# A change to a kernel

A Trainium2 kernel in raw Bass. Each change is traced through the code before it is run; then its result is given, and at the end why.

## The inputs

From the reference program:

~~~python
D_MODEL = 1024
BATCH = 1
SEQ = 2048
DEPTH = 1
HEAD_DIM = 64
GLA_HEADS = 4
GLA_DK = 32
GLA_DV = 64
GLA_RANK = 16
GLA_TAU = 16.0
GLA_CHUNK = 64
DSA_HEADS = 4
IDX_HEADS = 8
IDX_DIM = 64
DSA_TOPK_MAX = 256
Q_BLOCK = 128
SWA_HEADS = 8
SWA_KV_HEADS = 2
SWA_GROUP = SWA_HEADS // SWA_KV_HEADS
WINDOW = 128
D_MIX = GLA_HEADS * GLA_DV + DSA_HEADS * HEAD_DIM + SWA_HEADS * HEAD_DIM
REL_BUCKETS = 32
REL_MAX_DIST = 128
BIAS_HEADS = DSA_HEADS + SWA_HEADS
N_GROUPS = 4
EXPERTS_PER_GROUP = 8
N_EXPERTS = N_GROUPS * EXPERTS_PER_GROUP
TOP_K_IN_GROUP = 2
D_EXPERT = 512
EXPERT_BLOCK = 128
PLE_DIM = 256
EPS = 1e-6
IN_SPLITS = (
    GLA_HEADS * GLA_DK, GLA_HEADS * GLA_DK, GLA_HEADS * GLA_DV, GLA_HEADS * GLA_DV, GLA_RANK,
    DSA_HEADS * HEAD_DIM, HEAD_DIM, HEAD_DIM, IDX_HEADS * IDX_DIM, IDX_DIM, IDX_HEADS,
    SWA_HEADS * HEAD_DIM, SWA_KV_HEADS * HEAD_DIM, SWA_KV_HEADS * HEAD_DIM,
)
D_IN = sum(IN_SPLITS)
_drawn_inputs = setup_inputs
def setup_inputs(seed: int = 0) -> dict:
    key = jax.random.key(seed)
    ks = jax.random.split(key, 24)
    f32 = jnp.float32
    def nrm(k, shape, scale):
        return jax.random.normal(k, shape, f32) * scale
    return {
        'x': nrm(ks[0], (BATCH, SEQ, D_MODEL), 1.0),
        'p': nrm(ks[1], (DEPTH, BATCH, SEQ, PLE_DIM), 1.0),
        'rel_bias': nrm(ks[2], (REL_BUCKETS, BIAS_HEADS), 0.5),
        'g_mix': 1.0 + nrm(ks[3], (DEPTH, D_MODEL), 0.05),
        'w_in': nrm(ks[4], (DEPTH, D_MODEL, D_IN), D_MODEL ** -0.5),
        'gla_w_alpha': nrm(ks[5], (DEPTH, GLA_RANK, GLA_HEADS * GLA_DK), GLA_RANK ** -0.5),
        'gla_b_alpha': nrm(ks[6], (DEPTH, GLA_HEADS * GLA_DK), 0.1),
        'gla_g_norm': 1.0 + nrm(ks[7], (DEPTH, GLA_DV), 0.05),
        'swa_sinks': nrm(ks[8], (DEPTH, SWA_HEADS), 0.5),
        'w_out': nrm(ks[9], (DEPTH, D_MIX, D_MODEL), D_MIX ** -0.5),
        'g_ffn': 1.0 + nrm(ks[10], (DEPTH, D_MODEL), 0.05),
        'w_router_group': nrm(ks[11], (DEPTH, D_MODEL, N_GROUPS), D_MODEL ** -0.5),
        'b_router_group': nrm(ks[12], (DEPTH, N_GROUPS), 0.01),
        'w_router_expert': nrm(ks[13], (DEPTH, D_MODEL, N_EXPERTS), D_MODEL ** -0.5),
        'b_router_expert': nrm(ks[14], (DEPTH, N_EXPERTS), 0.01),
        'w_expert_gate': nrm(ks[15], (DEPTH, N_EXPERTS, D_MODEL, D_EXPERT), D_MODEL ** -0.5),
        'w_expert_up': nrm(ks[16], (DEPTH, N_EXPERTS, D_MODEL, D_EXPERT), D_MODEL ** -0.5),
        'w_expert_down': nrm(ks[17], (DEPTH, N_EXPERTS, D_EXPERT, D_MODEL), D_EXPERT ** -0.5),
        'w_ple': nrm(ks[18], (DEPTH, PLE_DIM, D_MODEL), PLE_DIM ** -0.5),
        'g_ple': 1.0 + nrm(ks[19], (DEPTH, D_MODEL), 0.05),
        'w_ple_gate': nrm(ks[20], (DEPTH, D_MODEL, D_MODEL), D_MODEL ** -0.5),
        'g_final': 1.0 + nrm(ks[21], (D_MODEL,), 0.05),
    }
def setup_inputs(seed=0):
    import zlib
    import numpy as np
    out = dict(_drawn_inputs(seed))
    spreads = {}
    factors = {'swa_sinks': 25.567, 'b_router_group': 4.235, 'b_router_expert': 4.846}
    for name, (base, spread) in spreads.items():
        noise = np.random.default_rng([zlib.crc32(name.encode()), seed]).standard_normal(out[name].shape)
        drawn = base * np.exp(spread * noise) if base else spread * noise
        out[name] = __import__('jax').numpy.asarray(drawn.astype(out[name].dtype))
    for name, factor in factors.items():
        out[name] = (out[name] * factor).astype(out[name].dtype)
    return out
~~~

## The kernel

This version passes the check below. Parts that the changes do not touch are left out, as marked.

~~~python
from contextlib import ExitStack
import numpy as np
import concourse.bass as bass
from concourse import mybir
F32 = mybir.dt.float32
BF16 = mybir.dt.bfloat16
F32R = mybir.dt.float32r
I32 = mybir.dt.int32
F16 = mybir.dt.float16
U8 = mybir.dt.uint8
ALU = mybir.AluOpType
ACT = mybir.ActivationFunctionType
AX = mybir.AxisListType.X
ts = bass.ts
P = 128
L = 2048
D = 1024
KD = D // P
NT = L // P
CH = 512
NCH = L // CH
TPC = CH // P
D_IN = 2520
EPS = 1e-6
GH, GK, GV, GR = 4, 32, 64, 16
GLA_TAU = 16.0
GC = 64
AH, HD = 4, 64
IH = 8
TOPK = 256
SH, SKV = 8, 2
WIN = 128
NB_BUCKETS = 32
NG, EPG, NE, FE = 4, 8, 32, 512
BLK = 128
NBLK = L * 2 // BLK + NE
PLE = 256
KP = PLE // P
EARLY = 7
NEG = -1.0e30
C_GQ, C_GK, C_GV, C_GG, C_GA = 0, 128, 256, 512, 768
C_DQ, C_DK, C_DV, C_IQ, C_IK, C_IW = 784, 1040, 1104, 1168, 1680, 1744
C_SQ, C_SK, C_SV = 1752, 2264, 2392
F_GQ, F_GK, F_DQ, F_IQ, F_SQ, F_SK, NFM = 0, 128, 256, 512, 1024, 1536, 1664
T_GV, T_GG, T_SV, T_GA, NTM = 0, 256, 512, 640, 656
NARROW = ((C_DV, 64), (C_IW, 8), (C_SV, 128), (C_GA, 16))
NW = sum(n for _, n in NARROW)
def bucket_ranges():
    def bucket(n):
        if n < NB_BUCKETS // 2:
            return n
        large = NB_BUCKETS // 2 + int(np.log(n / (NB_BUCKETS // 2)) / np.log(128 / (NB_BUCKETS // 2)) * (NB_BUCKETS // 2))
        return min(large, NB_BUCKETS - 1)
    out = []
    for n in range(WIN):
        if out and out[-1][0] == bucket(n):
            out[-1][2] = n
        else:
            out.append([bucket(n), n, n])
    return out
FIRST = [(None, ((C_IK, 64), (C_DK, 64)))] + [(F_IQ + 128 * i, ((C_IQ + 128 * i, 128),)) for i in range(4)]
# ... lines 62 to 77 stand in the diff
def width(j):
    return P * (j + 1)
NEAR = sum(width(j) for j in SCORED if j < MIDDLE)
def chunks(j):
    return [(c, min(c + CH, width(j))) for c in range(0, width(j), CH)]
def scores_of(S_low, S_high, j):
    tile, first = (S_low[0], SCORED[0]) if j < MIDDLE else (S_low[1], MIDDLE) if j < LOW else (S_high, LOW)
    at = sum(width(i) for i in range(first, j))
    return tile[:, at:at + width(j)]
def project_and_select(nc, outer, keep, home, near, x, g_mix, w_in, rel_bias, proj_f, proj_t, mask_dram, bias_rows, ident, ident_ready, layer_in, w_ple, e_dram, e_squares, operands):
    early, body = ExitStack(), ExitStack()
    with body as ctx:
        def sb(name, shape, dt=F32, stack=ctx):
            return stack.enter_context(nc.sbuf_tensor("p1_" + name, shape, dt))
        used = []
        def sem(name):
            used.append(nc.alloc_semaphore("p1_" + name))
            return used[-1]
        NX, NSLOT, NSTAGE, NI = 4, 4, 3, 2
        kA = sb("kA", [P, L], stack=keep)
        small = sb("small", [P, NT, HD + IH], stack=keep)
        S_low = near, sb("S_middle", [P, sum(width(j) for j in range(MIDDLE, LOW))])
        with early:
            xt = sb("xt", [P, NX, D], stack=early)
            w_iq3 = sb("w_iq3", [P, KD, P], stack=early)
            w_tm = sb("w_tm", [P, KD, NW], stack=early)
        S_high = sb("S_high", [P, sum(width(j) for j in range(LOW, NT))])
        kI = sb("kI", [P, L])
        aT = home[:, :].rearrange("p (k t) -> p k t", k=KD)
        ring = sb("ring", [P, NSLOT, KD, P])
        stage = sb("stage", [P, NSTAGE, CH])
        stage_sv = sb("stage_sv", [P, 2, SKV * HD + GR])
        qI = sb("qI", [P, 2, IP, P])
        relu = sb("relu", [P, NRELU, 2, CH])
        above, equal = sb("above", [P, L], U8), sb("equal", [P, L], U8)
        rank = sb("rank", [P, L], F16)
        tri, tri_big = sb("tri", [P, P]), sb("tri_big", [P, P])
        sign_of = sb("sign_of", [P, L], U8)
        hidden_first = sb("hidden_first", [P, 2 * P], U8)
        gain = sb("gain", [P, KD])
        ss, rs = sb("ss", [P, NT]), sb("rs", [P, NT])
        half, eps = sb("half", [P, 1]), sb("eps", [P, 1])
        flip = sb("flip", [P, 8], I32)
        cnt = sb("cnt", [P, 8])
        signs, sums = sb("signs", [P, len(LONE)]), sb("sums", [P, 8])
        ints = sb("ints", [P, 6, 1], I32)
        need = sb("need", [P, 2])
        raw, rows_of = sb("raw", [32 + SH, NB_BUCKETS]), sb("rows", [32 + SH, 384])
        raw_a, raw_s = raw[0:AH, :], raw[32:32 + SH, :]
        rows_a, rows_s = rows_of[0:AH, :], rows_of[32:32 + SH, :]
        psX = ctx.enter_context(nc.psum_tensor("p1_psX", [P, 2, CH], F32))
        psP = ctx.enter_context(nc.psum_tensor("p1_psP", [P, 2, CH], F32))
        psI = ctx.enter_context(nc.psum_tensor("p1_psI", [P, NI, 2, CH], F32))
        lower = psX[:, 0, 0:8].bitcast(I32)
        x_loaded = [sem(f"x_loaded{b}") for b in range(NX)]
        gain_loaded = sem("gain_loaded")
        w_loaded = [sem(f"w_loaded{b}") for b in range(NSLOT)]
        w_iq3_loaded, w_tm_loaded = sem("w_iq3_loaded"), sem("w_tm_loaded")
        raw_loaded, rows_stored = sem("raw_loaded"), sem("rows_stored")
        filled = sem("filled")
        pool_set = sem("pool_set")
        squared, rs_done, x_normed = sem("squared"), sem("rs_done"), sem("x_normed")
        turned, aT_done = sem("turned"), sem("aT_done")
        mm_done, copied, small_done = sem("mm_done"), sem("copied"), sem("small_done")
        stored = [sem(f"stored{b}") for b in range(NSTAGE)]
        sv_stored = [sem(f"sv_stored{b}") for b in range(2)]
        w_ready = sem("w_ready")
        qI_loaded = [sem(f"qI_loaded{b}") for b in range(2)]
        rel_done, relu_done, weighed = sem("rel_done"), sem("relu_done"), sem("weighed")
        half_summed, summed = sem("half_summed"), sem("summed")
        S_masked = sem("S_masked")
        chosen, mask_stored = sem("chosen"), sem("mask_stored")
        settled, told, first_masks = sem("settled"), sem("told"), sem("first_masks")
        step = sem("step")
        flipped = sem("flipped")
        lone_flipped, sensed = sem("lone_flipped"), sem("sensed")
        lone_stored = [sem(f"lone_stored{c}") for c in range(len(LONE))]
        wp = kI[:, :].rearrange("p (k n) -> p k n", k=KP)
        pt = relu[:, 0:2, :, :].rearrange("p b a n -> p (b a n)")[:, 0:EARLY * PLE].rearrange("p (j n) -> p j n", n=PLE)
        def side_of(j):
            if j >= LOW:
                return scores_of(S_low, S_high, SIDE_IN[j]).bitcast(F16)[:, 0:width(j)]
            return relu[:, :, :, :].rearrange("p b a n -> p (b a n)").bitcast(F16)[:, (j - 8) * 3 * CH:(j - 8) * 3 * CH + width(j)]
        pT = relu[:, :, :, :].rearrange("p b a n -> p (b a n)")[:, EARLY * PLE:EARLY * PLE + 2 * PLE].rearrange("p (b k t) -> p b k t", b=2, k=KP)
        freed = [j for j in range(8, LOW) if (j - 8) * 3 * CH * 2 < (EARLY + 2) * PLE * 4]
        assert not set(freed) & set(LONE)
        FREED = max(PICKED.index(j) for j in freed) + 1
        emb = ring[:, :, :, :].rearrange("p s k n -> p s (k n)")
        p_loaded, p_turned, pT_done = sem("p_loaded"), sem("p_turned"), sem("pT_done")
        e_done, e_squared, e_copied = sem("e_done"), sem("e_squared"), sem("e_copied")
        e_stored = [sem(f"e_stored{b}") for b in range(NSLOT)]
        products = []
        for c in range(NCH):
            products += [("f", m, c) for m in range(5)] + [("t", 512, NW, c * TPC + t) for t in range(TPC)]
        FIRST_N = len(products)
        products += [("f", 5 + m, c) for m in range(len(LATER)) for c in range(NCH)]
        products += [("t", h * 256, 256, t) for h in (1, 0) for t in range(NT)]
        tiles = FIRST + LATER
        place = {p[:3] if p[0] == "f" else (p[1], p[3]): i for i, p in enumerate(products)}
        through, n = {}, 0
        for i, p in enumerate(products):
            if (p[0] == "f" and tiles[p[1]][0] is not None) or (p[0] == "t" and p[2] == 256):
                through[i] = n
                n += 1
        STAGED = n
        def stage_free(eng, i):
            n = through[i] - NSTAGE
            if n >= 0:
                eng.wait_ge(stored[n % NSTAGE], 16 * (n // NSTAGE + 1))
        first_rel, n = {}, 0
        for j in SCORED:
            for i in range(IP):
                first_rel[j, i] = n
                n += len(chunks(j))
        NREL = n
        pieces = [(j, i, ci) for j in SCORED for i in range(IP) for ci in range(len(chunks(j)))]
        def ring_slot(m):
            return m if m < 4 else (m - 5) % NSLOT
        w_count, loads = {}, [0] * NSLOT
        for m in range(len(tiles)):
            if m != 4:
                loads[ring_slot(m)] += 16 * len(tiles[m][1])
                w_count[m] = loads[ring_slot(m)]
        first = lambda m, c: ("M", place["f", m, c])
        narrow = lambda t: ("M", place[512, t])
        order = [("Q", 0), ("Q", 1), ("X", 0), first(0, 0), ("X", 1), first(1, 0), ("Q", 2), first(2, 0), first(3, 0), first(4, 0), ("X", 2)]
        order += [narrow(t) for t in range(4)] + [("Q", 3)]
        done = 0
        for i in range(place["f", 0, 1], len(products)):
            if done == first_rel[4, 0] and ("X", 3) not in order:
                order += [("X", 3)]
            there = [j for j in SCORED if place[512, j // TPC * TPC + TPC - 1] + 1 <= i]
            last = first_rel[there[-1], IP - 1] + len(chunks(there[-1])) if there else done
            def behind(part):
                nonlocal done, order
                upto = min(last, done + 2)
                order += part + [("R", r) for r in range(done, upto)]
                done = upto
            if products[i][0] == "f" and done < last:
                behind([("H", i)])
            behind([("M", i)])
        assert done == NREL and [i for k, i in order if k == "M"] == list(range(len(products)))
        order += [("P", 0)]
        for i in range(EARLY):
            order += [("P", i + 1)] * (i + 1 < EARLY) + [("E", i)]
        LAST_R = max(n for n, o in enumerate(order) if o[0] == "R")
        halved = {o for o in order if o[0] == "H"}
        TOLD = [js for js in GROUPS if js[0] >= MIDDLE] + [(j,) for j in LONE]
        late = {j: i for i, j in enumerate(j for js in TOLD for j in js)}
        LATE_PICKS = [j for j in PICKED if j >= MIDDLE and j not in LONE]
        def deal():
            pe_at, pe_done, act_done = 0.0, {}, {}
            next_pe, act_at, pool_at, dve_at = 0, 25.0, 0.0, 0.0
            masked, told_at, out, dve_out = {}, {}, [], []
            ready, sensed_at, next_bit, half_way, ended = {}, {}, {}, {}, set()
            def on_pe(k):
                nonlocal pe_at, next_pe
                while next_pe <= k:
                    kind, i = order[next_pe]
                    if kind == "X":
                        pe_at += 11.0
                    elif kind == "H":
                        pe_at = max(pe_at, act_done.get(("M", i - 2), 0.0)) + 3.45
                    elif kind == "M":
                        p = products[i]
                        pe_at = max(pe_at, act_done.get(("M", i - 2), 0.0)) + (3.45 if ("H", i) in halved else 6.9 if p[0] == "f" else 3.0 if p[2] == NW else 3.5)
                    elif kind == "R":
                        j, _, ci = pieces[i]
                        c0, c1 = chunks(j)[ci]
                        pe_at = max(pe_at, act_done.get(("R", i - NI), 0.0)) + 0.2 + 0.9 * (c1 - c0) / CH
                    elif kind == "P":
                        pe_at = max(pe_at, act_done.get(("P", i - 2), 0.0)) + 0.4
                    elif kind == "E":
                        pe_at = max(pe_at, act_done["P", i], act_done.get(("E", i - 2), 0.0)) + 3.66
                    pe_done[order[next_pe]] = pe_at
                    next_pe += 1
            def between(t):
                for c, j in enumerate(LONE):
# ... lines 256 to 262 stand in the diff
                        b = half_way.pop(c)
                        dve_out.append(("F", (c, b)))
                        t += 0.07
                        if b > 0:
                            ready["C", (c, b - 1)] = t + 0.1
                        else:
                            ended.add(c)
                    elif sensed_at.get((c, next_bit[c]), 1e9) <= t:
                        half_way[c] = next_bit[c]
                        dve_out.append(("L", (c, next_bit[c])))
                        next_bit[c] -= 1
                        t += 0.07
                return t
            def picking(t, jj, js):
                while js[0] >= MIDDLE and js[jj] not in told_at:
                    yield None, t
                dve_out.append(("K", (js, jj)))
                W = width(js[jj])
                yield True, max(t + 0.2 + 0.0026 * W, told_at[js[jj]]) + 1.2 + 0.00115 * W if js[0] >= MIDDLE else t + 0.9 + 0.00625 * W
            def on_dve():
                t = SEARCH_AT
                for g, js in enumerate(GROUPS):
                    if g == TURN_LATE:
                        dve_out.append(("X", 0))
                        t += 11.0
                    while any(j not in masked for j in js):
                        yield None, t
                    t = max([t] + [masked[j] for j in js])
                    for b in range(NBITS, -1, -1):
                        for jj, j in enumerate(js):
# ... lines 293 to 301 stand in the diff
                        for go, t in picking(t, jj, js):
                            yield go, t
                        t = between(t)
                for c, j in enumerate(LONE):
                    while c not in ended:
                        yield True, t
                        t2 = between(t)
                        if t2 == t:
                            there = [sensed_at[k, b] for k, b in next_bit.items() if (k, b) in sensed_at] + [masked[k] for m, k in enumerate(LONE) if m not in next_bit and k in masked]
                            if not there:
                                yield None, t
                            else:
# ... lines 314 to 320 stand in the diff
            program, over = on_dve(), False
            def let_dve(until):
                nonlocal dve_at, over
                while not over and dve_at <= until:
                    go, t = next(program, ("over", dve_at))
                    dve_at = t
                    if go == "over":
                        over = True
                    if go is None:
                        return
            k = 0
            while k < len(order) or not over:
                if k < len(order) and order[k][0] in "XQH":
                    if order[k][0] == "Q":
                        act_at += 5.0
                    if order[k][0] != "X":
                        out.append(order[k])
                    k += 1
                    continue
                item = 1e9
                if k < len(order):
                    on_pe(k)
                    kind, i = order[k]
                    item = pe_done[order[k]]
                    if kind == "R" and i >= NRELU:
                        item = max(item, masked["piece", i - NRELU])
                let_dve(max(act_at, min(item, act_at + 3.0)))
                allowed = [(t, w) for w, t in ready.items() if w[0] == "C" or k > LAST_R]
                if allowed and max(min(allowed)[0], act_at) <= item + LEAN:
                    soonest = max(min(allowed)[0], act_at) + 0.1
                    t, what = max((a for a in allowed if a[0] <= soonest), key=lambda a: (a[1][0], a[1][1][-1] if a[1][0] == "C" else 0))
                    del ready[what]
                    act_at = max(act_at, t) + 0.05
                    if what[0] == "C":
                        act_at += 0.6 + 0.00077 * width(LONE[what[1][0]])
                        sensed_at[what[1]] = act_at + 0.1
                    else:
                        for j in what[1]:
                            act_at += 0.6 + 0.00077 * width(j)
                            told_at[j] = act_at + 0.1
                    out.append(what)
                    continue
                if item > 1e8:
                    act_at += 0.5
                    assert act_at < 2000.0
                    continue
                act_at = max(act_at, item)
                if kind == "M":
                    act_at += 2.4 if i not in through and products[i][0] == "f" else 0.65 if products[i][0] == "f" else 0.45
                    act_done["M", i] = act_at
                elif kind == "P":
                    act_at += 0.5
                    act_done["P", i] = act_at
                elif kind == "E":
                    act_at += 2.4
                    act_done["E", i] = act_at
                else:
                    j, h, ci = pieces[i]
                    c0, c1 = chunks(j)[ci]
                    act_at += 0.15 + 0.85 * (c1 - c0) / CH
                    act_done["R", i] = act_at
                    act_at += 0.1 + 1.2 * (c1 - c0) / CH
                    pool_at = max(pool_at, act_at + 0.2) + 2 * (0.25 + 1.05 * (c1 - c0) / CH)
                    masked["piece", i] = pool_at
                    if h == IP - 1 and ci == len(chunks(j)) - 1:
                        pool_at += 0.6
                        masked[j] = pool_at
                out.append(order[k])
                k += 1
            return out, dve_out, pe_at, act_at, dve_at
        act_order, dve_order, *ends = deal()
        assert [o for o in act_order if o[0] not in "CT"] == [o for o in order if o[0] != "X"]
        sensed_by = {o[1]: n for n, o in enumerate(o for o in act_order if o[0] == "C")}
        flipped_by, n = {}, 0
        for kind, i in dve_order:
            if kind == "S":
                flipped_by[i, NBITS - 1] = n = n + 1
            elif kind == "F":
                flipped_by[i[0], i[1] - 1] = n = n + 1
        block = ctx.enter_context(nc.Block())
        @block.sync
        def _(sp):
# ... lines 403 to 431 left out
            for i, p in enumerate(products):
# ... lines 433 to 462 left out
                if i == len(products) - 40:
                    sp.wait_ge(first_masks, 16 * (MIDDLE - SCORED[0]))
# ... lines 465 to 482 left out
        def _(pool):
# ... lines 484 to 491 left out
                pool.wait_ge(squared, t + 1)
                pool.tensor_tensor(ss[:, t:t + 1], ss[:, t:t + 1], eps[:, :], ALU.add).then_inc(rs_done, 1)
                pool.wait_ge(rs_done, 2 * t + 1)
                pool.tensor_tensor(rs[:, t:t + 1], ss[:, t:t + 1], half[:, :], ALU.pow).then_inc(rs_done, 1)
            for t in range(8):
                inverse_root(t)
            pool.memset(tri[:, :], 0.0).then_inc(pool_set, 1)
            pool.wait_ge(pool_set, 3)
            pool.affine_select(out=tri[:, :], in_=tri[:, :], compare_op=ALU.is_ge, fill=-1.0, base=0,
                               pattern=[[-1, P]], channel_multiplier=1).then_inc(pool_set, 1)
            pool.wait_ge(pool_set, 4)
            pool.tensor_scalar(tri_big[:, :], tri[:, :], -NEG, None, ALU.mult).then_inc(pool_set, 1)
            pool.memset(hidden_first[:, 0:P], 0.0).then_inc(pool_set, 1)
            pool.tensor_scalar(hidden_first[:, P:2 * P], tri[:, :], -1.0, None, ALU.mult).then_inc(pool_set, 1)
            pool.wait_ge(pool_set, 7)
            pool.dma_start(mask_dram[0, :, 0:P], hidden_first[:, P:2 * P]).then_inc(mask_stored, 16)
            pool.dma_start(mask_dram[1, :, 0:2 * P], hidden_first[:, :]).then_inc(mask_stored, 16)
            for t in range(8, LAST_X):
                inverse_root(t)
            def weigh_ready(c):
                pool.wait_ge(small_done, TPC * (c + 1))
                w = small[:, TPC * c:TPC * (c + 1), HD:HD + IH]
                pool.tensor_scalar(w, w, IH ** -0.5 * HD ** -0.5, None, ALU.mult).then_inc(w_ready, 1)
            def load_qI(j):
                n = j - SCORED[0]
                if n < 2 or j % TPC == 0:
                    for m in range(1, 5):
                        q = through[place["f", m, j // TPC]]
                        pool.wait_ge(stored[q % NSTAGE], 16 * (q // NSTAGE + 1))
                if n >= 2:
                    pool.wait_ge(rel_done, first_rel[j - 1, 0])
                pool.dma_start(qI[:, n % 2, :, :], proj_f[F_IQ:F_IQ + IH * HD, ts(j, P)].rearrange("(i p) t -> p i t", p=P)).then_inc(qI_loaded[n % 2], 16)
            def add(j, i, ci):
                n = first_rel[j, i] + ci
                c0, c1 = chunks(j)[ci]
                dst = scores_of(S_low, S_high, j)[:, c0:c1]
                pool.wait_ge(weighed, 2 * n + 1)
                if i == 0:
                    pool.engine_nop().then_inc(half_summed, 1)
                else:
                    pool.wait_ge(summed, n + 1 - len(chunks(j)))
                    pool.tensor_tensor(dst, dst, relu[:, n % NRELU, 0, 0:c1 - c0], ALU.add).then_inc(half_summed, 1)
                pool.wait_ge(weighed, 2 * n + 2)
                pool.wait_ge(half_summed, n + 1)
                pool.tensor_tensor(dst, dst, relu[:, n % NRELU, 1, 0:c1 - c0], ALU.add).then_inc(summed, 1)
            def scored(j):
                for i in range(IP):
                    for ci in range(len(chunks(j))):
                        add(j, i, ci)
                if 4 <= j and j + 2 < NT:
                    load_qI(j + 2)
                pool.wait_ge(summed, first_rel[j, IP - 1] + len(chunks(j)))
                diag = scores_of(S_low, S_high, j)[:, width(j) - P:width(j)]
                pool.tensor_tensor(diag, tri_big[:, :], diag, ALU.add).then_inc(S_masked, 1)
            pool.wait_ge(rs_done, 2 * LAST_X)
            pool.memset(rows_a[:, :], 0.0).then_inc(filled, 1)
            pool.memset(rows_s[:, :], NEG).then_inc(filled, 1)
            pool.wait_ge(filled, 2)
            pool.wait_ge(raw_loaded, 32)
            for b, lo, hi in bucket_ranges():
                at = slice(255 - hi, 256 - lo)
                n = hi - lo + 1
                pool.tensor_scalar(rows_a[:, at], raw_a[:, b:b + 1].broadcast_to([AH, n]), raw_a[:, NB_BUCKETS - 1:NB_BUCKETS], None,
                                   ALU.subtract).then_inc(filled, 1)
                pool.tensor_copy(rows_s[:, at], raw_s[:, b:b + 1].broadcast_to([SH, n])).then_inc(filled, 1)
            pool.wait_ge(filled, 2 + 2 * len(bucket_ranges()))
            weigh_ready(0)
            load_qI(2)
            load_qI(3)
            for t in range(LAST_X, NT):
                inverse_root(t)
            for j in (2, 3):
                scored(j)
            load_qI(4)
            load_qI(5)
            for j in SCORED[2:]:
                if j % TPC == 0:
                    weigh_ready(j // TPC)
                scored(j)
            for b in range(2):
                pool.wait_ge(qI_loaded[b], 16 * len(SCORED) // 2)
            for n, j in enumerate(PICKED):
                pool.wait_ge(chosen, n + 1)
                signal = first_masks if j < MIDDLE else lone_stored[LONE.index(j)] if j in LONE else mask_stored
                pool.dma_start(mask_dram[j, :, 0:width(j)], scores_of(S_low, S_high, j).bitcast(U8)[:, 0:width(j)]).then_inc(signal, 16)
            pool.wait_ge(mask_stored, 16 * (2 + len(LATE_PICKS)))
            for c in range(len(LONE)):
                pool.wait_ge(lone_stored[c], 16)
        @block.scalar
        def _(act):
            def square(t):
                act.wait_ge(x_loaded[t % NX], 16 * (t // NX + 1))
                act.wait_ge(squared, t)
                act.activation(relu[:, 0, :, :].rearrange("p a d -> p (a d)"), xt[:, t % NX, :], ACT.Square, scale=D ** -0.5,
                               accum_out=ss[:, t:t + 1]).then_inc(squared, 1)
            def copy(i):
                p = products[i]
                act.wait_ge(mm_done, i + 1)
                if p[0] == "f" and i not in through:
                    for h, keys in ((0, kI), (1, kA)):
                        for half in range(2):
                            ins = act.activation(keys[half * HD:(half + 1) * HD, p[2] * CH:(p[2] + 1) * CH], psP[h * HD:(h + 1) * HD, i % 2, :], ACT.Copy)
                    ins.then_inc(copied, 1)
                elif p[0] == "f":
                    n = tiles[p[1]][1][0][1]
                    stage_free(act, i)
                    act.activation(stage[0:n, through[i] % NSTAGE, :], psP[0:n, i % 2, :], ACT.Copy).then_inc(copied, 1)
                elif p[2] == NW:
                    t = p[3]
                    act.activation(small[:, t, :], psP[:, i % 2, 0:HD + IH], ACT.Copy).then_inc(small_done, 1)
                    if t >= 2:
                        act.wait_ge(sv_stored[t % 2], 16 * (t // 2))
                    act.activation(stage_sv[:, t % 2, :], psP[:, i % 2, HD + IH:NW], ACT.Copy).then_inc(copied, 1)
                else:
                    stage_free(act, i)
                    act.activation(stage[:, through[i] % NSTAGE, 0:256], psP[:, i % 2, 0:256], ACT.Copy).then_inc(copied, 1)
            def relu_of(n):
                j, i, ci = pieces[n]
                c0, c1 = chunks(j)[ci]
                act.wait_ge(rel_done, n + 1)
                if n >= NRELU:
                    act.wait_ge(summed, n + 1 - NRELU)
                else:
                    act.wait_ge(squared, NT)
                act.activation(relu[:, n % NRELU, :, 0:c1 - c0], psI[:, n % NI, :, 0:c1 - c0], ACT.Relu).then_inc(relu_done, 1)
            def weigh(n):
                j, i, ci = pieces[n]
                c0, c1 = chunks(j)[ci]
                if (i, ci) == (0, 0) and j % TPC == (2 if j < TPC else 0):
                    act.wait_ge(w_ready, j // TPC + 1)
                if n == first_rel[LOW, 0]:
                    act.wait_ge(mm_done, FIRST_N)
                act.wait_ge(relu_done, n + 1)
                for half in range(2):
                    src = relu[:, n % NRELU, half, 0:c1 - c0]
                    dst = scores_of(S_low, S_high, j)[:, c0:c1] if (i, half) == (0, 0) else src
                    h = HD + 2 * i + half
                    act.activation(dst, src, ACT.Copy, scale=small[:, j, h:h + 1]).then_inc(weighed, 1)
            def sense(c, b):
                j, col = LONE[c], 4 + c
                act.wait_ge(lone_flipped, flipped_by[c, b])
                if sensed_by[c, b] > 0:
                    act.wait_ge(sensed, sensed_by[c, b])
                act.activation(sign_of[:, 0:width(j)], scores_of(S_low, S_high, j), ACT.Sign, scale=-1.0, bias=flip[:, col:col + 1].bitcast(F32),
                               accum_out=signs[:, c:c + 1]).then_inc(sensed, 1)
            def tell(js):
                if js[0] in LONE:
                    act.wait_ge(settled, LONE.index(js[0]) + 1)
                else:
                    act.wait_ge(flipped, (GROUPS.index(js) + 1) * (NBITS + 1))
                for jj, j in enumerate(js):
                    if j < LOW:
                        act.wait_ge(summed, NREL)
# ... lines 645 to 651 stand in the diff
            def embed(i):
                act.wait_ge(p_turned, i + 1)
                if i >= 2:
                    act.wait_ge(e_done, i - 1)
                act.activation(pT[:, i % 2, :, :], psP[:, i % 2, 0:PLE].rearrange("p (k t) -> p k t", t=P), ACT.Copy).then_inc(pT_done, 1)
            def result(i):
                t = NT - EARLY + i
                ps, dst = psI[:, i % 2, :, :].rearrange("p a n -> p (a n)"), emb[:, i % NSLOT, :]
                act.wait_ge(e_done, i + 1)
                if i >= NSLOT:
                    act.wait_ge(e_stored[i % NSLOT], 16 * (i // NSLOT))
                act.activation(dst, ps, ACT.Square, scale=D ** -0.5, accum_out=e_squares[:, t:t + 1]).then_inc(e_squared, 1)
                act.wait_ge(e_squared, i + 1)
                act.activation(dst, ps, ACT.Copy).then_inc(e_copied, 1)
                act.wait_ge(e_copied, i + 1)
                act.dma_start(e_dram[ts(t, P), :], dst).then_inc(e_stored[i % NSLOT], 16)
            for at, (kind, i) in enumerate(act_order):
                if kind == "T":
                    tell(i)
                elif kind == "C":
                    sense(*i)
                elif kind == "Q":
                    for t in range(i * TPC, (i + 1) * TPC):
                        square(t)
                elif kind == "M":
                    copy(i)
                elif kind == "R":
                    if act_order[at - 1][0] != "R":
                        relu_of(i)
                    if act_order[at + 1][0] == "R":
                        relu_of(i + 1)
                    weigh(i)
                elif kind == "P":
                    embed(i)
                elif kind == "E":
                    result(i)
            for b in range(NSLOT):
                act.wait_ge(e_stored[b], 16 * len(range(b, EARLY, NSLOT)))
        @block.tensor
        def _(pe):
            pe.wait_ge(ident_ready, 2)
            def turn_x(t):
                pe.wait_ge(x_normed, t + 1)
                for b in range(2):
                    if t >= 1:
                        pe.wait_ge(aT_done, 2 * (t - 1) + b + 1)
                    for k in range(4):
                        mm = pe.transpose(psX[:, b, k * P:(k + 1) * P], xt[:, t % NX, (4 * b + k) * P:(4 * b + k + 1) * P], ident[:, :])
                    mm.then_inc(turned, 1)
            def product(i, k0=0, k1=KD):
                p = products[i]
                if i >= 2:
                    pe.wait_ge(copied, i - 1)
                if p[0] == "f":
                    m, c = p[1], p[2]
                    n = sum(w for _, w in tiles[m][1])
                    if m == 0:
                        pe.wait_ge(aT_done, 2 * TPC * (c + 1))
                    if c == 0 and m == 4:
                        pe.wait_ge(w_iq3_loaded, 16)
                    elif c == 0:
                        pe.wait_ge(w_loaded[ring_slot(m)], w_count[m])
                    for k in range(k0, k1):
                        w = w_iq3[:, k, :] if m == 4 else ring[:, ring_slot(m), k, 0:n]
                        mm = pe.matmul(psP[0:n, i % 2, :], w, aT[:, k, c * CH:(c + 1) * CH], start=k == 0, stop=k == KD - 1)
                else:
                    _, c0, n, t = p
                    if n == NW:
                        if t == 0:
                            pe.wait_ge(w_tm_loaded, 16 * len(NARROW))
                    elif t == 0:
                        slot = 2 * (c0 // 256)
                        pe.wait_ge(w_loaded[slot], loads[slot] + 16)
                    for k in range(KD):
                        if n == NW:
                            w = w_tm[:, k, :]
                        else:
                            slot = 2 * (c0 // 256)
                            w = ring[:, slot:slot + 2, :, :].rearrange("p s k n -> p (s k n)")[:, k * 256:(k + 1) * 256]
                        mm = pe.matmul(psP[:, i % 2, 0:n], aT[:, k, t * P:(t + 1) * P], w, start=k == 0, stop=k == KD - 1)
                if k1 == KD:
                    mm.then_inc(mm_done, 1)
            def rel(n):
# ... lines 735 to 737 left out
                if (i, ci) == (0, 0):
                    pe.wait_ge(qI_loaded[b % 2], 16 * (b // 2 + 1))
                    pe.wait_ge(copied, place["f", 0, (width(j) - 1) // CH] + 1)
# ... lines 741 to 779 left out
        def _(dve):
# ... lines 781 to 805 left out
            def count(col, j, value, compare=ALU.is_ge):
                nonlocal which
                W = width(j)
# ... lines 809 to 816 left out
            def count_bit(g, b, jj):
                nonlocal counted
                j = GROUPS[g][jj]
# ... lines 820 to 824 left out
            def next_values(g, b):
                nonlocal turned_bits
                n = len(GROUPS[g])
# ... lines 828 to 840 left out
            def lone_start(c):
                j, col = LONE[c], 4 + c
# ... lines 843 to 848 left out
            def lone_lower(c, b):
                col = 4 + c
                dve.wait_ge(sensed, sensed_by[c, b] + 1)
                lowered[c] = chain(dve.tensor_scalar(lower[:, col:col + 1], signs[:, c:c + 1], float(width(LONE[c]) + 1 - 2 * TOPK), float(1 << b),
# ... lines 853 to 858 left out
            def settle(c):
                j, col = LONE[c], 4 + c
# ... lines 861 to 890 left out
            def select(js, jj):
                nonlocal picked
                j = js[jj]
                W = width(j)
# ... lines 895 to 907 left out
            def pick(js, jj):
                nonlocal picked
                j = js[jj]
                col = 4 + LONE.index(j) if j in LONE else jj
                W = width(j)
# ... lines 913 to 927 left out
            for kind, i in dve_order:
# ... lines 929 to 942 left out
                elif kind == "K" and i[0][0] >= MIDDLE:
# ... lines 944 to 962 left out
    def sem(name):
        return outer.enter_context(nc.semaphore("p2_" + name))
# ... lines 965 to 970 left out
    tiles.update(nearA=view(P, AH, 2 * P), nearW=view(P, SH, 2 * WIN), qA=view(P, 2, AH // 2, P), koT=view(P, 2, P), lowT=view(P, 2, TPC, GR), wa=view(GR, P), ba=view(P, 1),
                 gn=view(P, GV), sink=view(P, SH))
# ... lines 973 to 1014 left out
def mixers(nc, outer, used, kA, small, loads, mask_dram, o_dram, y_dram, ident):
    with ExitStack() as ctx:
# ... lines 1017 to 1019 left out
        def sem(name):
            held.append(nc.alloc_semaphore("p2_" + name))
            return held[-1]
# ... lines 1023 to 1201 left out
        def _(sp):
            def load_mask(i):
                j = ORDER[i]
                sp.dma_start(mask[:, i % 2, 0:width(j)], mask_dram[j, :, 0:width(j)]).then_inc(mask_loaded[i % 2], 16)
# ... lines 1206 to 1327 left out
        def _(act):
# ... lines 1329 to 1336 left out
            for item in items:
                kind = item[0]
                if kind == "E":
                    u, h = item[1], item[2]
                    at, i = divmod(u, AP2)
                    W = width(block_of(u))
# ... lines 1343 to 1434 left out
        def _(pe):
            pe.wait_ge(both_set, 1)
            for item in items:
# ... lines 1438 to 1448 left out
                elif kind == "T":
                    u, sp = item[1], item[2]
                    j = block_of(u)
                    if sp in halves(u):
                        pe.wait_ge(exp_done, exps_before(u) + 2 * (halves(u).index(sp) + 1))
# ... lines 1454 to 1571 left out
        def _(dve):
# ... lines 1573 to 1579 left out
            for item in items:
                kind = item[0]
                if kind == "Q":
                    u, ci = item[1], item[2]
                    at, i = divmod(u, AP2)
                    W = width(block_of(u))
# ... lines 1586 to 1785 left out
        after(stt(out=em[:, :, :].rearrange("p j (g e) -> p j g e", e=EPG), in0=eg[:, :, :].unsqueeze(3).broadcast_to([P, B, NG, EPG]), scalar=NEG,
                  in1=E.rearrange("p j (g e) -> p j g e", e=EPG), op0=ALU.mult, op1=ALU.add))
# ... lines 1788 to 1808 left out
def mix(nc, outer, used, o_dram, x, weights, h_dram, f_dram, ident, router, picks, load_slice, load_rest, load_ahead):
    with ExitStack() as ctx:
        def sb(name, shape, dt=F32):
            return ctx.enter_context(nc.sbuf_tensor("p5_" + name, shape, dt))
        def sem(name):
            return outer.enter_context(nc.semaphore("p5_" + name))
# ... lines 1815 to 1970 left out
        def _(dve):
# ... lines 1972 to 2007 left out
            for t in range(NT):
# ... lines 2009 to 2018 left out
                if t in CHOOSE_AT:
                    dve.wait_ge(r_copied, t)
                    picks.choose(dve, after, scratch, picks.BATCH * CHOOSE_AT.index(t))
# ... lines 2022 to 2037 left out
        def sem(name):
            return outer.enter_context(nc.semaphore("p6_" + name))
# ... lines 2040 to 2042 left out
        before, ones = sb("before", [P, P]), sb("ones", [P, P])
# ... lines 2044 to 2247 left out
        def sem(name):
            return outer.enter_context(nc.semaphore("p7_" + name))
# ... lines 2250 to 2507 left out
    def sem(name):
        return outer.enter_context(nc.semaphore("p8_" + name))
# ... lines 2510 to 2539 left out
        def sem(name):
            return outer.enter_context(nc.semaphore("p8_" + name))
# ... lines 2542 to 2838 left out
~~~

## The check

Each version is built for the chip and then run in the instruction-level simulator with its race detector on. The run must end, and the outputs must be finite and agree with the reference within bounds. A version can fail by a data race, a semaphore race, a deadlock, NaN or inf, wrong values, a read of memory that it has not written, or a refusal by the build. The simulator fills memory that was never written with NaN and refuses most reads of bytes that still belong to an earlier tile. The race detector takes semaphore waits and drains, with what follows from them, as order. Queue order serves between TensorE's matmuls and transposes, except in the row-tile case below; on another engine it does not order a compute instruction's write after an earlier compute instruction's read, whatever the distance. It also counts as data races, when nothing orders them, two engines on one PSUM bank and 32-partition quadrant, reads included; two matmuls from different row tiles of one tiling mode into one bank and quadrant; and two Pool instructions in which different Q7 cores both read or both write the same 16 partitions, the cores being counted from each operand's start partition. A wait on an engine's compute instruction covers its earlier compute instructions. Most reads of SBUF or PSUM bytes last written under another tensor's name are refused, padding included.

## Change 1, to the kernel above

~~~diff
--- before.py
+++ after.py
@@ -62,16 +62,16 @@
 LATER = ([(F_DQ + 128 * i, ((C_DQ + 128 * i, 128),)) for i in range(2)] + [(F_SQ + 128 * i, ((C_SQ + 128 * i, 128),)) for i in range(4)]
          + [(F_SK, ((C_SK, 128),)), (F_GQ, ((C_GQ, 128),)), (F_GK, ((C_GK, 128),))])
 SCORED = list(range(2, NT))
-GROUPS = [(2, 3), (4, 5), (6, 7), (8, 9, 10), (14, 15)]
-LONE = [11, 12, 13]
-SIDE_IN = {12: 8, 14: 9, 15: 10, 13: 11}
+GROUPS = [(2, 3), (4, 5), (6, 7), (8, 9, 10), (11, 15)]
+LONE = [12, 13, 14]
+SIDE_IN = {15: 8, 12: 9, 13: 10, 14: 11}
 MIDDLE, LOW = 8, 12
 NRELU = 3
 IP = IH // 2
 NBITS = 31
 PICKED = [j for js in GROUPS for j in js] + LONE
 TURN_LATE = 0
-SEARCH_AT, LEAN, COUNT = 100.0, 0.3, 0.13
+SEARCH_AT, LEAN, COUNT = 100.0, 0.3, 0.25
 LAST_X = 12
 W_END, G_END = 0.97, 0.95
 ORDER = [0, 1, 2, 3, 5, 7, 9, 11, 13, 15, 14, 12, 10, 8, 6, 4]
@@ -256,7 +256,7 @@
                     if c not in next_bit:
                         if masked.get(j, 1e9) <= t:
                             dve_out.append(("S", c))
-                            t += COUNT + 0.00104 * width(j) + 0.55
+                            t += COUNT + 0.00106 * width(j) + 0.55
                             next_bit[c] = NBITS - 1
                             ready["C", (c, NBITS - 1)] = t + 0.1
                     elif c in half_way:
@@ -293,9 +293,9 @@
                             yield True, t
                             t = between(t)
                             dve_out.append(("N", (g, b, jj)))
-                            t += COUNT + 0.00104 * width(j)
+                            t += COUNT + 0.00106 * width(j)
                         dve_out.append(("B", (g, b)))
-                        t += 0.45
+                        t += 0.4
                     if js[0] >= MIDDLE:
                         ready["T", js] = t + 0.1
                     for jj in range(len(js)):
@@ -314,7 +314,7 @@
                                 t2 = max(t, min(there))
                         t = t2
                     dve_out.append(("Z", c))
-                    t += COUNT + 0.00104 * width(j) + 2.3
+                    t += COUNT + 0.00106 * width(j) + 2.3
                     ready["T", (j,)] = t + 0.1
                     for go, t in picking(t, 0, (j,)):
                         yield go, t
@@ -645,7 +645,7 @@
                     elif SIDE_IN[j] in LONE:
                         act.wait_ge(lone_stored[LONE.index(SIDE_IN[j])], 16)
                     else:
-                        act.wait_ge(mask_stored, 16 * (2 + len([i for i in LATE_PICKS if i < LOW])))
+                        act.wait_ge(mask_stored, 16 * (2 + 1 + max(LATE_PICKS.index(i) for group in GROUPS if SIDE_IN[j] in group for i in group)))
                     col = 4 + LONE.index(j) if j in LONE else jj
                     act.activation(side_of(j), scores_of(S_low, S_high, j), ACT.Sign, scale=-1.0, bias=flip[:, col:col + 1].bitcast(F32),
                                    accum_out=sums[:, col:col + 1]).then_inc(told, 1)
~~~

### Trace

1. The diff, hunk by hunk.
 - Constants: `GROUPS` ends in `(11, 15)`, `LONE = [12, 13, 14]`, `SIDE_IN = {15: 8, 12: 9, 13: 10, 14: 11}`, and `COUNT` becomes 0.25. This touches the search grouping, the side buffers, `lone_stored` and `mask_stored`.
 - `between`, `on_dve` (two hunks): cost numbers of `deal()`, which only orders instructions.
 - `tell`: the threshold of the `mask_stored` wait changes.

2. Derived lists. `PICKED` = 2..10, 11, 15, 12, 13, 14. `LATE_PICKS` = [8, 9, 10, 11, 15]. `TOLD` = (8,9,10), (11,15), (12,), (13,), (14,). `late` gives 8→0, 9→1, 10→2, 11→3, 15→4. `freed` tests (j-8)*3072 < 9*256*4 = 9216: 8, 9 and 10 pass, while 11 gives 9216 and fails. `FREED` = 9. The assertion against `LONE` holds.

3. Does each side buffer fit? `side_of(15)` needs 2048 F16 = 4096 bytes in scores 8, which hold 1152*4 = 4608. 12 needs 3328 of 5120, 13 needs 3584 of 5632, and 14 needs 3840 of 6144. `side_of(11)` is in `relu`, F16 elements 4608 to 6144, exactly the 3*2*512*2 available. `pT` ends at float 2304, byte 9216, where `side_of(11)` begins. No overlap.

4. Is `relu` idle when 11 is told? `if j < LOW: act.wait_ge(summed, NREL)` still covers j = 11, and group tells are allowed only with `k > LAST_R`. That closes it.

5. Are column and signal choices consistent? `tell((11, 15))` takes the `flipped` branch with 5*32 = 160, and columns 0 and 1. The lone blocks use columns 4, 5 and 6. On Pool, 11 and 15 signal `mask_stored`, and 12, 13 and 14 signal `lone_stored[0..2]`. The last Pool wait is 16*(2+5) = 112 plus three lone waits. Counts agree.

6. Cost numbers. A changed `deal()` can change the order. `sensed_by` and `flipped_by` are computed from that order, and its assertion on the non-C/T items compares the same list, so thresholds follow. `picking` still requires `told_at` before a late pick. The lone settling "Z" comes after every group pick. No wait cycle appears in the printed lines; the DVE bodies for N, B, L, F and Z are left out.

7. The new wait, by number. No `SIDE_IN` value is in `LONE` now, so 12 to 15 all use the else branch.
 - 15, side in 8: the group (8,9,10) has greatest index 2, so 16*(2+1+2) = 80.
 - 12 (side 9) and 13 (side 10): 80.
 - 14, side in 11: the group (11,15) has greatest index 4, so 112.
 The two early stores give 32; 8, 9 and 10 bring 80; 11 brings 96; 15 brings 112.

8. Can the waits hang? Value 80 needs `chosen` for 8, 9 and 10, picked before group (11,15) is told. Value 112 needs 15's store, and 15 is chosen before the lone blocks settle. Pool issues the stores in `PICKED` order with only `chosen` waits. Both are reachable.

9. Is 80 met only by the stores of blocks 0, 1, 8, 9 and 10? In `tell((11, 15))` block 11 comes first: it waits for `summed`, runs its Sign activation and increments `told` to 4. Only then does Act reach block 15 and `act.wait_ge(mask_stored, 80)`. Meanwhile DVE may pick 11: `picking` asks only that `js[jj]` is in `told_at`, and `late` is a per-block index. The wait inside `pick` is left out, but both point to a wait for 11's own `told`. After that pick Pool passes `chosen` 10 and issues `mask_dram[11]`, which adds 16 to `mask_stored`.

10. Does anything order that increment after the wait for 80, or after the stores of 8, 9 and 10? Pool's loop is `pool.wait_ge(chosen, n + 1)` then `dma_start`, with no wait on an earlier store. Queue order does not help: the Trainium skill's DMA page says DMAs through one engine are not ordered, and that with two DMAs in flight on one semaphore a later one's early completions can fill the count. With the store of 8 unfinished, 9, 10 and 11 could supply the 80. Act would then write `side_of(15)` over scores 8 while the store of 8 still reads them.

11. Did the former grouping have this hole? Group (14,15) told 14 first, and 14 itself waited for 80, before any pick of that group could exist. At that moment exactly 32+48 = 80 had been issued, so the wait was exact. The second wait, for 15, and block 12's later one repeated a value already known. Moving 11, which has no `mask_stored` wait, to the head of the group removes that gate.

12. Remaining waits. Those of 12 and 13 for 80 follow Act's wait for 15, so they add no new first crossing. The 112 for 14 equals all increments ever made on that semaphore, so it is exact. The lone picks do not touch `mask_stored`.

13. Could timing hide it? The search of (11,15) takes 32 rounds after 8 to 10 are picked, so in a nominal run the value is 80 long before. That is time, not a semaphore order. A checker that follows semaphore order sees 11's increment unordered with a first wait for 80. A hidden group-wide `told` wait in `pick` could still close it.

14. Weighing: sizes, columns and totals hold and no deadlock shows. The open point is `mask_stored` at 80 in block 15's tell, which block 11's store can also meet. The resulting overwrite of scores 8 follows from that same missing order. The forecast is a semaphore race, with real uncertainty about the omitted `pick` wait and the large time gap.

Verdict before the run: it fails with a semaphore race (chance of passing: 42 in 100).

### Result

The version failed with a semaphore race.

~~~text
SemaphoreRace: Pool (I-1487) increments semaphore 153:p1_mask_stored from 80 to 96 and is not ordered after Activation (I-3091)'s wait for it >= 80, which can be met by Pool (I-1481) (incremented it to 48), Pool (I-1483) (incremented it to 64), Pool (I-1485) (incremented it to 80) and also by Pool (I-1483) (incremented it to 64), Pool (I-1485) (incremented it to 80) and this update: on hardware the wait may pass after either.
~~~

## Trying a fix

Steps 9 and 10 found it: I-1487 is Pool's store of block 11 (80 to 96), I-1481, I-1483 and I-1485 those of 8, 9 and 10, and I-3091 the wait in block 15's tell. Pool must see 80 before it issues block 11's store.

~~~diff
--- before.py
+++ after.py
@@ -573,4 +573,6 @@
             for n, j in enumerate(PICKED):
                 pool.wait_ge(chosen, n + 1)
+                if j == GROUPS[-1][0]:
+                    pool.wait_ge(mask_stored, 16 * (2 + LATE_PICKS.index(j)))
                 signal = first_masks if j < MIDDLE else lone_stored[LONE.index(j)] if j in LONE else mask_stored
                 pool.dma_start(mask_dram[j, :, 0:width(j)], scores_of(S_low, S_high, j).bitcast(U8)[:, 0:width(j)]).then_inc(signal, 16)
~~~

`LATE_PICKS.index(11)` is 3, so Pool waits for 16*5 = 80, all that it has issued by then. The increments of 11 and 15 then follow the ones that Act's waits for 80 count, and 112 remains the total. The new wait needs only stores already in flight, so no cycle arises. The remaining risk is a second fault in the left-out picking code or in a left-out user of `mask_stored`. Chance of passing: 85 in 100.

The patched version passed the check.

The run confirms that Pool's wait closes the race in the simulator; it was not run on a chip. The patch cures the fault. It gives up any overlap of block 11's store with those of 8, 9 and 10. "Pool must see 80" is too strong: Act could likely wait for 80 before telling 11. That I-3091 is block 15's wait is inferred, as 12 and 13 wait for 80 too; the patch covers all three.

## Why change 1 failed

A wait on a shared DMA count is safe from a further increment when that increment is ordered after the wait or after the increments that it counts. The message applies this rule, and the Trainium skill's DMA page gives its ground: stores in flight together can fill one count early. Before the change, block 14 led its group and waited for 80 before either pick. A chip could overwrite scores 8 while they are being stored, though the long search between the stores makes that unlikely; this was not run on a chip.

The trace in hindsight. The forecast was right. Steps 9 and 10 decided it, and step 11 found the lost gate. Recounted, 32 + 48 = 80 and 32 + 80 = 112 hold, as do 160 for `flipped` and 9216 bytes for the side buffer. Step 9 rested on the left-out wait inside `pick`, and step 13 left a group-wide `told` wait open; the result settles that nothing there orders block 11's store after the reported wait. Step 6 left the DVE bodies open; the patched version keeps the same groups and the same generated order, so they hold in the simulator.

To carry over. When a regrouping changes which block of a group is handled first, check that every wait on a shared DMA count still comes before any further store on that semaphore can be issued, or that such a store is itself held until the counted ones have landed. A threshold that names the right total does not by itself name the right stores.
